# A change to a kernel

A Trainium2 kernel in raw Bass. Each change is traced through the code before it is run; then its result is given, and at the end why.

## The inputs

From the reference program:

~~~python
D_MODEL = 1024
BATCH = 1
SEQ = 512
DEPTH = 2
GRID_W = 64
CTX_LEN = 256
N_MIXERS = 2
N_CONV_LAYERS = (DEPTH + 1) // 2
N_ATTN_LAYERS = DEPTH // 2
CONV_WIDTH = 31
HEAD_DIM = 64
N_HEADS = D_MODEL // HEAD_DIM
N_KV_HEADS = N_HEADS // 4
GQA_GROUP = N_HEADS // N_KV_HEADS
QKV_DIM = (N_HEADS + 2 * N_KV_HEADS) * HEAD_DIM
WINDOW = 128
BLOCK = 128
ROPE_BASE = 10000.0
D_FF = 2816
FFN_CONV_WIDTH = 3
EPS = 1e-6
NEG = -1e30
DEPTH_2 = 1
MIX_WIDTH = D_MODEL
ATTN_HEADS = 6
ATTN_KV_HEADS = 2
ATTN_GROUP = ATTN_HEADS // ATTN_KV_HEADS
ATTN_WIDTH = ATTN_HEADS * HEAD_DIM
ATTN_KV_WIDTH = ATTN_KV_HEADS * HEAD_DIM
BLOCK_Q = 128
N_BUCKETS = 32
MAX_EXACT = N_BUCKETS // 2
MAX_DISTANCE = WINDOW
RWKV_HEADS = 6
RWKV_HEAD_DIM = 64
RWKV_WIDTH = RWKV_HEADS * RWKV_HEAD_DIM
D_DECAY_LORA = 32
D_AAA_LORA = 32
D_MV_LORA = 16
D_GATE_LORA = 64
RWKV_SHIFT_COLS = 3 * RWKV_WIDTH + D_DECAY_LORA + D_AAA_LORA + D_GATE_LORA
MEM_TOKENS = 256
MEM_HEADS = 4
CONV_WIDTH_2 = 3
def setup_inputs(seed=0):
    out = dict(first_inputs(seed))
    for name, value in second_inputs(seed + 1).items():
        if name != "x":
            out[name + "_2"] = value
    return out
def setup_inputs(seed=0):
    import zlib
    import numpy as np
    out = dict(_drawn_inputs(seed))
    spreads = {}
    factors = {'norm1_g': 3.09,
     'conv_b_pw1': 8.0,
     'conv_b_dw': 4.605,
     'conv_ln_g': 2.749,
     'conv_ln_b': 7.936,
     'conv_b_pw2': 4.519,
     'attn_sink': 64.0,
     'ffn_b_dw': 4.151,
     'attn_q_norm_2': 5.678,
     'attn_k_norm_2': 5.225,
     'attn_sinks_2': 41.488,
     'rwkv_w2_2': 8.394,
     'rwkv_k_k_2': 26.946,
     'rwkv_ln_b_2': 33.91,
     'mem_norm_g_2': 6.989,
     'mem_q_norm_2': 8.0,
     'mem_k_norm_2': 8.0,
     'conv_b_2': 11.91,
     'rel_bias_2': 4.381,
     'rwkv_a2_2': 3.026,
     'rwkv_k_a_2': 4.545,
     'rwkv_ln_w_2': 6.387,
     'ffn_norm_g_2': 2.743}
    for name, (base, spread) in spreads.items():
        noise = np.random.default_rng([zlib.crc32(name.encode()), seed]).standard_normal(out[name].shape)
        drawn = base * np.exp(spread * noise) if base else spread * noise
        out[name] = jnp.asarray(drawn.astype(out[name].dtype))
    for name, factor in factors.items():
        out[name] = (out[name] * factor).astype(out[name].dtype)
    return out
~~~

## The kernel

This version passes the check below. Parts that the changes do not touch are left out, as marked.

~~~python
from contextlib import ExitStack
import concourse.bass as bass
from concourse import mybir
import numpy as np
P = 128
D = 1024
KD = D // P
SEQ = 512
CTX = 256
TOK = SEQ + CTX
DFF = 2816
FT = DFF // P
HALF = FT // 2
HD = 64
# ... lines 15 to 31 left out
LEVELS = 6
def done(n):
    return n + LEAD
# ... lines 35 to 52 left out
STREAMS += [("qkv", 12, 8), ("wo", 8, 8)]
# ... lines 54 to 89 left out
    before = np.where(k >= q, 0.0, NEG).astype(np.float32)
    after = np.where(k <= q, 0.0, NEG).astype(np.float32)
# ... lines 92 to 116 left out
class Program:
    def __init__(self, nc, ctx, A):
# ... lines 119 to 125 left out
        def at(name, offset, shape, dt=F32):
            return nc.alloc_sbuf_tensor_at(name, [P] + shape, dt, offset=offset)
# ... lines 128 to 153 left out
        self.one = at("one", region(32), [8])
# ... lines 155 to 169 left out
        r_s = region(8 * TOK * 4)
        self.r_s = r_s
        assert self.top <= nc.sbuf_usable_end, (self.top, nc.sbuf_usable_end)
        ln = TOK * 4
        self.n_sq = at("n_sq", r_s, [2, TOK])
        self.n_t = at("n_t", r_s + 2 * ln, [2, TOK])
        self.n_y = at("n_y", r_s + 4 * ln, [2, TOK])
        self.f_a = at("f_a", r_s, [2, TOK])
        self.f_b = at("f_b", r_s + 2 * ln, [2, TOK])
        self.gate = at("gate", r_s + 6 * ln, [2, TOK])
        self.mod_t = at("mod_t", r_s + 6 * ln, [2, P])
        self.x_rows = at("x_rows", r_g, [6, D])
        self.p_rows = at("p_rows", r_g + 6 * D * 4, [PT, P])
        self.m_rows = at("m_rows", r_s + 12288, [2, D])
        self.rt = at("rt", r_s + 20480, [SEQ])
        self.rt0 = at("rt0", r_s + 11264, [SEQ])
# ... lines 186 to 196 left out
        ada_s = at("ada_s", r_s, [2, KD, 256])
# ... lines 198 to 204 left out
        self.cv = at("cv", r_g + KD * self.vw * 4, [KD, TOK])
        o = r_g
        def nxt(name, shape, dt=F32):
            nonlocal o
            t = at(name, o, shape, dt)
            o += int(np.prod(shape)) * 4
            return t
        self.kf = nxt("kf", [2 * SEQ + 2 * P])
        self.q2 = nxt("q2", [8, 2, SEQ], F32R)
        r_k = o
        self.k_hi = nxt("k_hi", [4, TOK], F32R)
        self.k_lo = nxt("k_lo", [4, TOK], F32R)
        self.fr = nxt("fr", [4 * P], F32R)
        self.nsk = nxt("nsk", [16])
        assert o <= r_g + 2 * HALF * TOK * 4, o - r_g
# ... lines 220 to 226 stand in the diff
        assert o <= r_s + 8 * ln
        o = r_s
        self.p2 = nxt("p2", [3, 264])
        self.pt2 = nxt("pt2", [2, 2 * 6 * P])
        assert o <= r_s + 16 * 1024
        o = r_s + 16 * 1024
        self.bias_lo = nxt("bias_lo", [6, 2 * P], F32R)
        k2_lo = [nxt("k2_lo0", [SEQ], F32R), at("k2_lo1", self.mod_rows_at, [SEQ], F32R)]
        self.k2_lo = k2_lo
        assert o <= r_s + 8 * ln
        o = r_g
        self.k2_hi = nxt("k2_hi", [2, SEQ], F32R)
        self.fr2 = nxt("fr2", [2 * P], F32R)
        assert o <= r_g + 2 * 640 * 4
        o = r_g + 2 * 640 * 4
# ... lines 242 to 257 left out
        self.tz = at("tz", r_s + 13312, [6, 2 * P])
        o = r_s
# ... lines 260 to 262 left out
        assert o <= r_s + 6 * 512 * 4
        o = r_s + 6 * 512 * 4
        self.ex = nxt("ex", [2, 3, SEQ])
        o = r_s
        self.m4 = nxt("m4", [2, 6, 512])
        assert o <= r_s + 8 * ln
# ... lines 269 to 284 left out
        self.at = at
        self.ps = ctx.enter_context(nc.psum_tensor("ps", [P, 4096], F32))
    def sem(self, name, counting=True):
        return self.ctx.enter_context(self.nc.semaphore(name))
# ... lines 289 to 302 left out
        full = 0
    for i in range(4 * full, n):
        yield i // 4, i % 4
def build(nc, A, out, stop=None):
    with ExitStack() as ctx:
        build_in(nc, ctx, A, out, stop)
def build_in(nc, ctx, A, out, stop):
    M = Program(nc, ctx, A)
    sem = M.sem
    ident, ones, head1 = M.kb[:, 0:P], M.kb[:, P:2 * P], M.kb[:, 2 * P:3 * P]
    s_kb = sem("s_kb", False)
    s_cst = sem("s_cst", False)
    s_rows = sem("s_rows", False)
    s_raw = [sem(f"s_raw{i}", False) for i in range(2)]
    s_ada = [sem(f"s_ada{i}", False) for i in range(ADA_FIRST)]
    s_mod = [sem(f"s_mod{i}", False) for i in range(4)]
# ... lines 319 to 324 stand in the diff
    lo_ready = sem("lo_ready")
    tile_done = sem("tile_done")
    evac = sem("evac")
    ada_used = sem("ada_used")
    start_t = sem("start_t")
    start_c = sem("start_c")
    zero_ready = sem("zero_ready")
    sc_ready = sem("sc_ready")
    mod_rows = sem("mod_rows")
    mod_t = sem("mod_t")
    mod_ready = sem("mod_ready")
    sq_ready = sem("sq_ready")
    sq_used = sem("sq_used")
    stat_ready = sem("stat_ready")
    rms_ready = sem("rms_ready")
    rstd_ready = sem("rstd_ready")
# ... lines 341 to 354 left out
    rest_t = sem("rest_t")
# ... lines 356 to 358 left out
    tap_done = sem("tap_done")
    pool_tap = sem("pool_tap")
    tap_prod = sem("tap_prod")
    cv_ready = sem("cv_ready")
    cv_cent = sem("cv_cent")
    diag_ready = sem("diag_ready")
    pe_taps = sem("pe_taps")
    ln_sd = sem("ln_sd")
    ln_rt = sem("ln_rt")
    ln_back = sem("ln_back")
    mu_ready = sem("mu_ready")
    mid_ready = sem("mid_ready")
    taps_ready = sem("taps_ready")
    silu_ready = sem("silu_ready")
    prod_ready = sem("prod_ready")
    ghi_ready = sem("ghi_ready")
# ... lines 375 to 381 stand in the diff
    att_s = sem("att_s")
    att_m = sem("att_m")
    att_p = sem("att_p")
    att_n = sem("att_n")
    att_t = sem("att_t")
    att_ea = sem("att_ea")
    att_ed = sem("att_ed")
    att_o = sem("att_o")
    att_h = sem("att_h")
    att_x = sem("att_x")
    fr_ready = sem("fr_ready")
    q_sum = sem("q_sum")
    q_hi = sem("q_hi")
    q_lo = sem("q_lo")
    k_lo = sem("k_lo")
# ... lines 397 to 399 left out
    order = ["start", "ada", "n10", "pw1", "ln", "pw2", "n20", "ffn0", "n11", "qkv", "attn", "wo",
# ... lines 401 to 403 left out
    streams_of = {"pw1": ["pw1"], "pw2": ["pw2"], "qkv": ["qkv"], "wo": ["wo"],
# ... lines 405 to 411 left out
    w_src = {"pw1": rows(A["conv_w_pw1"][0], 8), "pw2": rows(A["conv_w_pw2"][0], 8),
             "qkv": rows(A["attn_w_qkv"][0], 8), "wo": rows(A["attn_w_o"][0], 8),
# ... lines 414 to 429 left out
    def load_stream(sp, name):
        K, q0 = ROWS_OF[name], Q0[name]
        n, full = N_CHUNKS[name], N_CHUNKS[name] // 4
        def one(it, u):
# ... lines 434 to 437 left out
            sp.wait_ge(lo_ready, done(q0 + 4 * it + u - 1))
            sp.dma_start(M.raw[:, slot, 0:K * P].rearrange("p (k c) -> p k c", c=P),
                         w_src[name][:, :, bass.ds(c, P)]).then_inc(s_raw[slot], 16)
        if full >= 2 and name not in ("qkv", "w_in"):
# ... lines 442 to 446 left out
        for i in range(4 * full, n):
            if name == "qkv" and i == 2:
                sp.wait_ge(tile_done, done(Q0["qkv"]))
# ... lines 450 to 453 left out
    def low_stream(pool, name, first=0, last=None):
        K, q0 = ROWS_OF[name], Q0[name]
        n, full = N_CHUNKS[name], N_CHUNKS[name] // 4
        def one(it, u):
            slot = (q0 + u) % 2
            pool.wait_ge(hi_ready, done(q0 + 4 * it + u + 1))
            pool.tensor_tensor(M.w_lo[:, slot, 0:K * P], M.raw[:, slot, 0:K * P],
                               M.w_hi[:, slot, 0:K * P].bitcast(F32), ALU.subtract).then_inc(lo_ready, 1)
# ... lines 462 to 473 left out
    AFTER = {"up00": "n20", "qkv": "n11", "up10": "n21"}
    def low_rest(pool, name):
        K, q0 = ROWS_OF[name], Q0[name]
        for it, u in peeled_chunks(pool, N_CHUNKS[name]):
# ... lines 478 to 481 left out
            pool.tensor_tensor(M.w_lo[:, slot, 0:K * P], M.raw[:, slot, 0:K * P],
                               M.w_hi[:, slot, 0:K * P].bitcast(F32), ALU.subtract).then_inc(lo_ready, 1)
# ... lines 484 to 507 left out
    def tile_products(pe, name, u, t0, tn, k, at=None, ends=None):
# ... lines 509 to 513 left out
        at = t0 if at is None else at
# ... lines 515 to 519 left out
    def chunk_start(pe, name, it, u):
        q0 = Q0[name]
        pe.wait_ge(lo_ready, done(q0 + 4 * it + u + 1))
# ... lines 523 to 526 left out
    def products(pe, name, it, u, segs, from_g=0):
# ... lines 528 to 575 left out
        at = {"pw2": (2, 7), "down01": (0, 5), "wo": (0, 5)}[name]
# ... lines 577 to 618 left out
        for it, u in peeled_chunks(pe, N_CHUNKS[name]) if woven else chunks(pe, N_CHUNKS[name]):
# ... lines 620 to 626 left out
    def start_sp(sp):
        sp.dma_start(M.kb[:, :], A["k_base"]).then_inc(s_kb, 16)
        sp.wait_ge(zero_ready, done(1))
        for name, r in PARAM_ROWS:
            src = A[name]
            if name.endswith("norm_2") and r == 1:
                c = COL[name]
                for half in (0, 1):
                    sp.dma_start(M.p_rows[c % P:c % P + 1, c // P, half * HD:(half + 1) * HD], src)\
# ... lines 636 to 665 left out
    def pw1_sp(sp):
        def w(i):
# ... lines 668 to 670 left out
            if i >= 2:
                sp.wait_ge(lo_ready, done(q0 + i - 1))
# ... lines 673 to 719 left out
    def start_act(act):
# ... lines 721 to 729 left out
        act.wait_ge(zero_ready, done(2))
# ... lines 731 to 741 left out
        at = mods_at(g) + n % 4 // 2 * P
# ... lines 743 to 770 left out
    def group_act(act, g, layer, column):
# ... lines 772 to 774 left out
        rows_ = M.mod_rows[:, g % 4 * 256:(g % 4 + 1) * 256]
        act.activation(rows_, M.ps[:, mods_at(g):mods_at(g) + 256], ACT.Copy).then_inc(mod_rows, 1)
# ... lines 777 to 779 left out
        at = layer * 6 * D + column
        dst = mod_dram[:, at:at + 1024].rearrange("s (j q c) -> s q j c", j=2, q=4)
        for q in range(4):
            act.dma_start(dst[:, q, :, :], rows_[32 * q:32 * q + 2, :].rearrange("s (j c) -> s j c", j=2))\
# ... lines 784 to 791 left out
    def taps_pe(pe, j):
        pe.wait_ge(v_ready, done(j + 1))
        pe.wait_ge(diag_ready, done(j + 1))
# ... lines 795 to 858 left out
    NORM_Q = {"n10": 0, "ln": Q0["pw2"], "n20": Q0["up00"], "n11": Q0["qkv"], "n21": Q0["up10"]}
# ... lines 860 to 903 left out
    def square_act(act, name, n):
        before = sums_before(name)
# ... lines 906 to 912 left out
        if n == 0:
# ... lines 914 to 916 left out
            if name == "n21":
                act.wait_ge(att_x, done(16))
# ... lines 919 to 955 left out
        at = part_cols(norm, part)[0]
# ... lines 957 to 981 left out
    def half_low_dve(dve, norm, k):
# ... lines 983 to 985 left out
        dve.scalar_tensor_tensor(out=M.x_lo[:, k, t0:t1], in0=half_ps(norm, k), scalar=half_scale(norm, 0, k)[1],
                                 in1=M.x_hi[:, k, t0:t1].bitcast(F32), op0=ALU.add, op1=ALU.subtract).then_inc(half_x, 1)
# ... lines 988 to 1002 left out
    def rest_high_act(act, norm, k):
        t0, t1 = PARTS[norm][1]
        act.wait_ge(rest_t, done(8 * SPLIT.index(norm) + k + 1))
# ... lines 1006 to 1011 left out
    def rest_pool(pool, norm):
        t0, t1 = PARTS[norm][1]
        ni = SPLIT.index(norm)
        def low(k):
            pool.wait_ge(rest_y, done(8 * ni + k + 1))
            pool.tensor_tensor(M.x_lo[:, k, t0:t1], M.n_y[:, k % 2, t0:t1], M.x_hi[:, k, t0:t1].bitcast(F32),
                               ALU.subtract).then_inc(x_ready, 1)
        pool.wait_ge(rest_r, done(ni + 1))
        for k in range(KD):
            wait_h(pool, norm, k, 1)
            pool.tensor_tensor(rest_tile(norm, k), M.h[:, k, t0:t1], rest_root(norm), ALU.mult).then_inc(rest_t, 1)
# ... lines 1023 to 1102 left out
    mix_stat, mix_t, mix_sd = sem("mix_stat"), sem("mix_t"), sem("mix_sd")
    ffn2_stat, ffn2_sd = sem("ffn2_stat"), sem("ffn2_sd")
    scaled = sem("scaled")
# ... lines 1106 to 1123 left out
    def parts_dve(dve, X, k):
        t0, t1 = X.cols
        dve.wait_ge(X.high, done(k + 1))
        dve.scalar_tensor_tensor(out=X.lo[:, k, :], in0=M.h[:, k, t0:t1], scalar=X.gain(k),
                                 in1=X.hi[:, k, :].bitcast(F32), op0=ALU.mult, op1=ALU.subtract).then_inc(X.x, 1)
# ... lines 1129 to 1155 left out
    def mix_stats_act(act):
        act.wait_ge(mix_t, done(1))
# ... lines 1158 to 1163 left out
    def mix_stats_dve(dve):
# ... lines 1165 to 1167 left out
        dve.tensor_tensor(M.rt0[:, :], odd(3), M.rt0[:, :], ALU.add).then_inc(mix_t, 1)
# ... lines 1169 to 1212 left out
    def norm_dve(dve, name):
# ... lines 1214 to 1225 left out
        def low(k):
            dve.wait_ge(y_ready, done(8 * i + k + 1))
            dve.tensor_tensor(M.x_lo[:, k, 0:w], M.n_y[:, k % 2, 0:w], M.x_hi[:, k, 0:w].bitcast(F32),
                              ALU.subtract).then_inc(x_ready, 1)
# ... lines 1230 to 1235 left out
    def prime(eng, sems):
        for s_ in sems:
            eng.drain().then_inc(s_, LEAD)
# ... lines 1239 to 1250 left out
    h_count = {"start": "start", "ada": "start", "n10": "start", "pw1": "start", "ln": "start", "pw2": "pw2",
               "n20": "pw2", "ffn0": "down01", "n11": "down01", "qkv": "down01", "attn": "down01", "wo": "wo",
# ... lines 1253 to 1271 left out
    M.rows_out_t = rows_out
# ... lines 1273 to 1279 left out
    def pw1_dve(dve):
# ... lines 1281 to 1290 left out
        dve.wait_ge(zero_ready, done(3))
        gated(0)
        for j in range(8):
# ... lines 1294 to 1309 left out
            dve.wait_ge(pool_tap, done(SUMS * (j + 1)))
            dve.tensor_tensor(M.pair(j % 2), M.pc[:, j % 2, :], M.pair(j % 2), ALU.add).then_inc(tap_done, 1)
    SUMS = POOL_TAPS - 1
    def tap_act(act, j, n):
# ... lines 1314 to 1318 left out
        elif m >= PT_RING:
            act.wait_ge(pool_tap, done(m - PT_RING + 1))
# ... lines 1321 to 1323 left out
        for t0, t1, at in ((0, SEQ, VLAT), (SEQ, TOK, VCTX)):
            ins = act.activation(dst[:, t0:t1], M.vp[:, j % 3, at - PAD + tap:at - PAD + tap + t1 - t0], ACT.Identity,
                                 scale=M.prm[:, c:c + 1], bias=0.0)
        ins.then_inc(tap_prod, 1)
    def sum_pool(pool, j, n):
        m = SUMS * j + n - 1
        acc = M.pc[:, j % 2, :]
        pool.wait_ge(tap_prod, done(POOL_TAPS * j + n + 1))
        if n > 1:
            pool.wait_ge(pool_tap, done(m))
        pool.tensor_tensor(acc, acc, M.pt[:, m % PT_RING, :], ALU.add).then_inc(pool_tap, 1)
# ... lines 1335 to 1421 left out
    def diag_pool(pool, j):
# ... lines 1423 to 1427 left out
        ins.then_inc(diag_ready, 1)
# ... lines 1429 to 1498 left out
    def up_act(act, b, hf, w):
# ... lines 1500 to 1502 left out
        for i in range(2 * HALF):
# ... lines 1504 to 1510 left out
            if b == 2:
                act.wait_ge(scaled, done(g + (1 - 4 * HALF)))
# ... lines 1513 to 1524 left out
    def up_dve(dve, b, hf, w):
# ... lines 1526 to 1529 left out
        for it, u in chunks(dve, 2 * HALF):
            if b == 2:
# ... lines 1532 to 1534 left out
                if u % 2:
                    ins.then_inc(scaled, 1)
# ... lines 1537 to 1558 left out
            dve.tensor_tensor(g_lo[:, bass.ds(j, 1), 0:w], M.pair(pb, 0, w),
                              g_hi[:, bass.ds(j, 1), 0:w].bitcast(F32), ALU.subtract).then_inc(g_ready, 1)
            dve.drain().then_inc(evac, 2)
    def plain_high(act, name):
        for it, u in chunks(act, N_CHUNKS[name]):
# ... lines 1564 to 1609 left out
        def __init__(self, scores, nk, parts, place, at=0, sink=None):
# ... lines 1611 to 1643 left out
    def att_pe(pe, X, first=None):
# ... lines 1645 to 1652 left out
        def turn(u):
            x = X.units[u]
            pe.wait_ge(att_n, done(X.u0 + u + 1))
            for m, (k0, nk, _) in enumerate(x.parts):
                j = X.piece[u] + m
                if j >= 3:
# ... lines 1659 to 1661 left out
                    else:
                        pe.wait_ge(att_ed, done(X.ed0 + count))
# ... lines 1664 to 1667 left out
        def values(g, quarter):
            grp, e = X.groups[g], X.last[g]
            if quarter == 0:
                pe.wait_ge(att_ea, done(X.ea0 + X.brought_a[e]))
                pe.wait_ge(att_ed, done(X.ed0 + X.brought_d[e]))
                if g:
                    pe.wait_ge(att_x, done(X.g0 + g))
# ... lines 1675 to 1703 left out
    def att_dve(dve, X):
        n_u = len(X.units)
        def negated(u):
# ... lines 1707 to 1710 left out
            if x.sink:
                dve.tensor_scalar(M.sm_neg[:, b:b + 1], M.sm_max[:, b:b + 1], -SCALE, x.sink[1], ALU.mult, ALU.min)\
                    .then_inc(att_m, 1)
            else:
                dve.tensor_scalar(M.sm_neg[:, b:b + 1], M.sm_max[:, b:b + 1], -SCALE, None, ALU.mult).then_inc(att_m, 1)
        def inverse(u):
# ... lines 1717 to 1724 left out
            dve.tensor_scalar(p, p, M.sm_rd[:, b:b + 1], None, ALU.mult).then_inc(att_n, 1)
        def low(g):
            grp = X.groups[g]
            dve.wait_ge(att_h, done(X.g0 + g + 1))
            dve.tensor_tensor(grp.lo, grp.acc, grp.hi.bitcast(F32), ALU.subtract).then_inc(att_x, 1)
        for u in range(n_u + LOW):
# ... lines 1731 to 1734 left out
            if 0 <= u - OUT_D < n_u:
                bring_out(dve, dve.tensor_copy, X, u - OUT_D, "D", att_t, att_ed)
            for g in X.groups_at(u, LOW):
                low(g)
    def att_act(act, X):
        n_u = len(X.units)
        def exps(u):
            x, b = X.units[u], u % 4
            act.wait_ge(att_m, done(X.u0 + u + 1))
# ... lines 1744 to 1756 left out
        for u in range(n_u + LOW):
            if u < n_u:
                exps(u)
            if 0 <= u - OUT_A < n_u:
                bring_out(act, copy, X, u - OUT_A, "A", att_t, att_ea)
            for g in X.groups_at(u, HIGH):
                high_part(g)
    kf_cos, kf_sin = M.kf[:, 0:SEQ], M.kf[:, SEQ:2 * SEQ]
    kf_mask = 2 * SEQ
    def qkv_segs(it, u):
        return LAT if not isinstance(it, int) or 4 * it + u < 8 else BOTH
    QUARTERS = [slice(32 * i, 32 * i + 32) for i in range(4)]
    def rope_ps(n):
        return M.pair((Q0["qkv"] + n) % 4, SEQ, 2 * SEQ)
    def qkv_ps(n, t0=0, t1=SEQ):
# ... lines 1772 to 1778 stand in the diff
            act.wait_ge(q_sum, done(n + 1))
# ... lines 1780 to 1795 stand in the diff
                keys_high(2)
                keys_high(3)
# ... lines 1798 to 1807 stand in the diff
                act.activation(M.fr[:, 2 * P:4 * P], M.kf[:, kf_mask:kf_mask + 2 * P], ACT.Copy).then_inc(fr_ready, 1)
            if 2 <= n < 10:
                split(n - 2)
            if n == 9:
                keys_high(0)
                keys_high(1)
    def qkv_pe(pe):
        first_two_halves(pe, "qkv", "n11", 1)
        for n in range(12):
            if n >= 4:
                if n < 8:
                    pe.wait_ge(q_lo, done(n - 3))
                else:
                    pe.wait_ge(q_lo, done(min(n - 3, 8)))
            if n >= 12 - 2:
                pe.wait_ge(evac, done(Q0["qkv"] + n - 1))
            if n == 8:
                pe.wait_ge(x_ready, done(8 * (NN["n11"] + 1)))
            if n >= 2:
                products(pe, "qkv", n // 4, n % 4, qkv_segs(n // 4, n % 4))
            if n == 2:
                pe.wait_ge(half_sd, done(2 * SPLIT.index("n11") + 2))
            if n == 3:
                pe.wait_ge(rest_r, done(SPLIT.index("n11") + 1))
    def qkv_dve(dve):
        dve.wait_ge(s_kf, 16)
        def low(n):
            dve.wait_ge(q_hi, done(n + 1))
# ... lines 1836 to 1848 stand in the diff
            dve.wait_ge(rope_r, done(n + 1))
# ... lines 1850 to 1856 stand in the diff
            else:
                dve.tensor_tensor(M.k_[:, n - 8, 0:SEQ], rope_ps(n), M.gate[:, n % 2, 0:SEQ], ALU.add).then_inc(rope_c, 1)
            if n == 5:
# ... lines 1860 to 1867 stand in the diff
            for c in range(2):
                at = 2048 + t * 256 + c * P
                mm = pe.transpose(M.ps[:, at:at + P], M.v_[:, c, t * P:(t + 1) * P], ident)
        mm.then_inc(turn_t, 1)
    def values_turned_act(act):
        act.wait_ge(turn_t, done(1))
        act.activation(M.vt, M.ps[:, 2048:2048 + 1536].rearrange("p (t c) -> p t c", c=256), ACT.Copy).then_inc(turn_c, 1)
    def groups1():
        eye_r = M.fr[:, 0:P]
        before, after = M.fr[:, 2 * P:3 * P], M.fr[:, 3 * P:4 * P]
        out_ = []
        for g in range(4):
            for i in range(4):
                lo, hi = max(i - 1, 0), min(i + 1, 3)
                nb = (hi - lo + 1) * P
                nk = CTX + nb
                heads = []
                for r in range(4):
# ... lines 1886 to 1888 left out
                    scores = [(at, nb, q, M.k_hi[:, g, lo * P:(hi + 1) * P], True),
                              (at, nb, q, M.k_lo[:, g, lo * P:(hi + 1) * P], False)]
# ... lines 1891 to 1894 left out
                    scores += [(SEQ, CTX, q, M.k_hi[:, g, SEQ:TOK], True), (SEQ, CTX, q, M.k_lo[:, g, SEQ:TOK], False)]
                    def place(pt, r=r):
                        return pt.rearrange("p (t r k) -> p t r k", r=4, k=P)[:, :, r, :]
                    heads.append(Unit(scores, nk, [(0, nb, "A"), (nb, CTX, "A")], place, at,
                                      (M.sinks[:, h:h + 1], M.nsk[:, h:h + 1])))
                def products(pt, g=g, tiles=list(range(lo, hi + 1)) + [4, 5]):
                    pt4 = pt.rearrange("p (t r k) -> p t r k", r=4, k=P)
                    for n, t in enumerate(tiles):
                        for a in (0, 1):
                            yield (M.ps[a * HD:(a + 1) * HD, OUT_BANK * 512:OUT_BANK * 512 + 2 * P]
                                   .rearrange("p (c k) -> p c k", c=2),
                                   M.vt[:, t, g * HD:(g + 1) * HD], pt4[:, n, a::2, :], n == 0, n == len(tiles) - 1)
                t_ = slice(i * P, (i + 1) * P)
                out_.append(Group(heads, products,
                                  M.ps[:, OUT_BANK * 512:OUT_BANK * 512 + 2 * P].rearrange("p (c k) -> p c k", c=2),
                                  M.x_hi[:, 2 * g:2 * g + 2, t_], M.x_lo[:, 2 * g:2 * g + 2, t_]))
        return out_
    ATT1 = Attention(groups1(), M.p1, M.pt1, (0, 0, 0, 0, 0))
# ... lines 1913 to 1919 stand in the diff
        att_dve(dve, ATT1)
    def wo_dve(dve):
        q0 = Q0["wo"]
        def piece(n):
            m = PIECES[n][0]
            piece_dve(dve, "wo", n, M.mods[:, 48 + 16 + m, 0:1])
        for m in range(6):
            dve.wait_ge(tile_done, done(q0 + m + 1))
            o = M.h[:, m, 0:SEQ]
            dve.scalar_tensor_tensor(out=o, in0=M.pair((q0 + m) % 4, 0, SEQ), scalar=M.mods[:, 48 + 16 + m, 0:1],
                                     in1=o, op0=ALU.mult, op1=ALU.add).then_inc(evac, 1)
            dve.drain().then_inc(h_ready, 1)
            early_dve(dve, "wo", m)
        tail_dve(dve, "wo", piece)
    class Steps:
# ... lines 1935 to 1977 left out
    V_S = Steps("step_v", ["fr", "head6", "head7", "head0", "head1", "qlo0", "head2", "qlo1", "head3", "qlo2", "y7", "head4",
                           "y8", "head5", "qlo4", "y9", "qlo5", "y10", "mklo", "y11", "y12", "y13", "klo", "y14",
                           "y15", "y16", "blo"] + [f"z{n}" for n in N4]
                + ["rk0", "roots", "rk1", "kn0", "bonus0", "abc0", "rk2", "kn1", "bonus1", "abc1", "kn2", "bonus2", "abc2"]
                + ["ezs"]
                + [x for n in N4 for x in vector_steps(n)] + ["lo2", "var3", "yn3", "y33", "lo3"])
    P_S = Steps("step_p", [f"{x}{c}" for c in C3 for x in ("kk", "sq")] + [f"lv{e}{gr}{n}" for n in N4 for e in range(1, LEVELS) for gr in (0, 1)])
# ... lines 1985 to 2056 left out
        V_S.mark(dve.scalar_tensor_tensor(out=x if i in (3, 6, 7) else odd(r, w), in0=x, scalar=M.col(gain),
                                          in1=odd(r, w), op0=ALU.mult, op1=ALU.mult), f"head{i}")
    def q_a(i, rows_):
        return M.pj_r[rows_, i if i < 4 else 11 + i, :].rearrange("p (a b) -> p a b", a=2)
    def q_b(i, rows_):
        if i < 4:
            return M.h_r[rows_, 2 * i:2 * i + 2, SEQ:TOK]
        return M.x_hi[rows_, 2 * i - 4:2 * i - 2, SEQ:TOK]
    UP, LO = slice(0, HD), slice(HD, P)
    def q_ps(i, rows_):
        return odd(head_tile(i)[3])[rows_, :].rearrange("p (a b) -> p a b", a=2)
# ... lines 2068 to 2071 left out
    def q_low(dve, i):
        S_S.after(dve, f"qhi{i}")
        dve.tensor_tensor(q_a(i, LO), q_ps(i, UP), q_a(i, UP).bitcast(F32), ALU.subtract)
        V_S.mark(dve.tensor_tensor(q_b(i, UP), q_ps(i, LO), q_b(i, LO).bitcast(F32), ALU.subtract), f"qlo{i}")
# ... lines 2076 to 2178 left out
    def w_in_dve(dve):
# ... lines 2180 to 2194 left out
        for p in range(17):
# ... lines 2196 to 2203 left out
            if p == 0:
                S_S.after(dve, "fr")
                V_S.mark(dve.scalar_tensor_tensor(out=M.sk2[HD:P, :, :], in0=M.sinks[HD:P, 16:22].unsqueeze(2)
                                                  .to_broadcast([HD, 6, 2]), scalar=1.0 / (HD * SCALE),
                                                  in1=M.sk2[HD:P, :, :].bitcast(F32), op0=ALU.mult, op1=ALU.subtract), "fr")
# ... lines 2209 to 2214 left out
            if p == 10:
                S_S.after(dve, "mkhi")
                for b in (0, 1):
                    ins = dve.tensor_tensor(M.x_lo[:, 2 * b:2 * b + 2, SEQ:TOK], halves(odd(b)),
                                            M.x_hi[:, 2 * b:2 * b + 2, SEQ:TOK].bitcast(F32), ALU.subtract)
# ... lines 2220 to 2223 left out
            if p == 13:
                S_S.after(dve, "khi")
                for g in (0, 1):
                    ins = dve.tensor_tensor(M.k2_lo[g][:, :], odd(g), M.k2_hi[:, g, :].bitcast(F32), ALU.subtract)
                V_S.mark(ins, "klo")
            if p == 16:
                S_S.after(dve, "bhi")
                for n in range(3):
                    ins = dve.scalar_tensor_tensor(out=M.bias_lo[:, 2 * n:2 * n + 2, :], in0=halves(odd(BIAS_BANK[n])),
                                                   scalar=1.0 / SCALE, in1=M.bias[:, 2 * n:2 * n + 2, :].bitcast(F32),
                                                   op0=ALU.mult, op1=ALU.subtract)
                V_S.mark(ins, "blo")
        add_previous(16)
    def groups2():
        out_ = []
        for i in range(4):
# ... lines 2240 to 2242 left out
            for hh in range(6):
# ... lines 2244 to 2246 left out
                q = (q_a, q_b)[hh % 2](c, slice(0, P))[:, i // 2, i % 2 * P:(i % 2 + 1) * P]
# ... lines 2248 to 2264 left out
            t_ = slice(i * P, (i + 1) * P)
# ... lines 2266 to 2268 left out
        for hh in range(4):
            rows_ = slice(HD * (hh % 2), HD * (hh % 2) + HD)
            heads = []
            for i in range(4):
                def place(pt, i=i):
                    return pt[:, 0:8 * P].rearrange("p (t r k) -> p t r k", r=4, k=P)[:, :, i, :]
                q = (q_a, q_b)[hh % 2](4 + hh // 2, slice(0, P))[:, i // 2, i % 2 * P:(i % 2 + 1) * P]
                heads.append(Unit([(0, CTX, q, M.x_hi[:, hh, SEQ:TOK], True), (0, CTX, q, M.x_lo[:, hh, SEQ:TOK], False)],
                                  CTX, [(0, CTX, "AD"[i % 2])], place))
            def products(pt, hh=hh, rows_=rows_):
                for t in range(2):
                    yield (M.ps[rows_, OUT_BANK * 512:OUT_BANK * 512 + SEQ],
                           M.pj[:, 3, t * 256 + hh * HD:t * 256 + (hh + 1) * HD], pt[:, t * SEQ:(t + 1) * SEQ],
                           t == 0, t == 1)
            out_.append(Group(heads, products, M.ps[rows_, OUT_BANK * 512:OUT_BANK * 512 + SEQ],
                              M.x_hi[rows_, 6 + hh // 2, 0:SEQ], M.x_lo[rows_, 6 + hh // 2, 0:SEQ]))
# ... lines 2285 to 2299 left out
    def rw_pre_dve(dve):
# ... lines 2301 to 2303 left out
        P_S.after(dve, "sq2")
        def keys(c):
            S_S.after(dve, f"a{c}")
            dve.tensor_scalar(M.dd[:, :], a_t[c], 1.0, M.col("rwkv_k_a_2", c), ALU.subtract, ALU.mult)
# ... lines 2308 to 2343 left out
    def rw_pre_act(act):
# ... lines 2345 to 2364 left out
        def exps(c):
# ... lines 2366 to 2369 left out
            for n in N4:
                t = slice(n * P, (n + 1) * P)
# ... lines 2372 to 2389 left out
    def rw_pre_pe(pe):
        P_S.after(pe, "sq2")
# ... lines 2392 to 2398 left out
        pe.wait_ge(att_x, done(ATT2.after_all()[1]))
# ... lines 2400 to 2449 left out
    def head_rows(hh):
        return slice(HD * (hh % 2), HD * (hh % 2) + HD)
    def by_parity(hh):
        at = (6 + hh % 2) * 512 + (hh // 2) * HD
# ... lines 2454 to 2462 left out
    def level(eng, n, e, gr):
        hs = slice(3 * gr, 3 * gr + 3)
        return eng.tensor_tensor(M.lv[:, hs, :], M.m4[:, n % 2, hs, 0:HD],
                                 k_level(e).unsqueeze(1).to_broadcast([P, 3, HD]), ALU.mult)
    def rw_pre_pool(pool):
        pool.wait_ge(evac, done(Q0["w_out"]))
        for c in C3:
            P_S.mark(pool.tensor_scalar(M.kk[:, c, :], k_t[c], M.col("rwkv_k_k_2", c), zero_col, ALU.mult, ALU.add), f"kk{c}")
            P_S.after(pool, f"kk{c}")
            P_S.mark(pool.tensor_tensor(M.kk_sq[:, c, :], M.kk[:, c, :], M.kk[:, c, :], ALU.mult), f"sq{c}")
    def rw_pool(pool):
        for n in N4:
            for e in range(1, LEVELS):
                for gr in (0, 1):
# ... lines 2477 to 2480 left out
                    P_S.mark(level(pool, n, e, gr), f"lv{e}{gr}{n}")
    HALVES = (slice(0, HD), slice(HD, P))
    def rw_pe(pe):
        def mats(n):
            t = slice(n * P, (n + 1) * P)
            t0, t1 = slice(n * P, n * P + HD), slice(n * P + HD, (n + 1) * P)
# ... lines 2487 to 2512 left out
        def level_times_inv(n, e, gr, hs):
            P_S.after(pe, f"lv{e}{gr}{n}")
# ... lines 2515 to 2532 left out
        def tokens(n, q_):
            t = slice(n * P, (n + 1) * P)
# ... lines 2535 to 2542 left out
        def x0(n, half):
            b = HALVES[half]
            if half == 0:
# ... lines 2546 to 2550 left out
            t = slice(n * P + half * HD, n * P + half * HD + HD)
            for c in C3:
                pair_ = (2 * c, 2 * c + 1)
                for hh in pair_:
                    mm = pe.matmul(by_parity(hh)[b, :], M.m4[:, n % 2, hh, 2 * P + half * HD:2 * P + half * HD + HD],
                                   M.tok[:, 2, hh * HD:(hh + 1) * HD], start=True, stop=(n == 0 and half == 0))
                for hh in pair_ if n else ():
                    r = head_rows(hh)
                    mm = pe.matmul(by_parity(hh)[b, :], kk_t[c][r, t], M.z[r, c, :], start=False, stop=(half == 0))
                for hh in pair_ if half else ():
                    mm = pe.matmul(by_parity(hh)[b, :], M.m4[:, n % 2, hh, HD:P],
                                   M.u[:, hh * HD:(hh + 1) * HD], start=False, stop=True)
            T_S.mark(mm, f"x0{'ab'[half]}{n}")
        def u(n, half):
            b = HALVES[half]
            S_S.after(pe, f"x0{'ab'[half]}{n}")
# ... lines 2567 to 2569 left out
            T_S.mark(mm, f"u{'ab'[half]}{n}")
# ... lines 2571 to 2583 left out
        def y(n):
            S_S.after(pe, f"ub{n}")
            t = slice(n * P, (n + 1) * P)
# ... lines 2587 to 2629 left out
        for half in (0, 1):
            x0(3, half)
            u(3, half)
# ... lines 2633 to 2650 left out
    def rw_act(act):
        def x0(n, half):
            b = HALVES[half]
            T_S.after(act, f"x0{'ab'[half]}{n}")
            for p in (0, 1):
                ins = act.activation(of_parity(M.x0[b, :], p), heads(bank(6 + p, 192)[b, :]), ACT.Copy)
            S_S.mark(ins, f"x0{'ab'[half]}{n}")
        def u(n, half):
            b = HALVES[half]
            T_S.after(act, f"u{'ab'[half]}{n}")
            S_S.mark(act.activation(M.u[b, :], bank(6)[b, :], ACT.Copy), f"u{'ab'[half]}{n}")
# ... lines 2662 to 2697 left out
        for half in (0, 1):
            x0(3, half)
            u(3, half)
        for step in (deviation, turned, high_part):
            step(3)
    def rw_dve(dve):
        eye3 = k_eye.unsqueeze(1).to_broadcast([P, 3, HD])
        def masked(n, gr):
            hs = slice(3 * gr, 3 * gr + 3)
# ... lines 2707 to 2712 left out
        def inv_start(n, gr):
            hs = slice(3 * gr, 3 * gr + 3)
# ... lines 2715 to 2719 left out
        def inv_sums(n, e, gr):
            hs = slice(3 * gr, 3 * gr + 3)
# ... lines 2722 to 2767 left out
        def low_part(n):
            S_S.after(dve, f"hi{n}")
            V_S.mark(dve.tensor_tensor(M.x_lo[:, 3:6, n * P:(n + 1) * P], M.y1[:, :, :],
                                       M.x_hi[:, 3:6, n * P:(n + 1) * P].bitcast(F32), ALU.subtract), f"lo{n}")
        of_last = {3: (variance,), 4: (normed, state), 5: (gated,)}
        for n in N4:
            if n == 0:
                S_S.after(dve, "zero")
            if n == 1:
                dve.wait_ge(zero_ready, done(4))
# ... lines 2778 to 2803 left out
            dve.tensor_tensor(o, M.pair((q0 + m) % 4, 0, SEQ), o, ALU.add).then_inc(evac, 1)
            dve.drain().then_inc(h_ready, 1)
            early_dve(dve, "w_out", m)
        early_dve(dve, "w_out", 8)
    M.n_param_dma = count_param_dmas()
    block = ctx.enter_context(nc.Block())
    @block.sync
    def _(sp):
        prime(sp, [])
        start_sp(sp)
        ada_first_load(sp, range(ADA_BY_ACT, ADA_FIRST))
        for name in used_streams:
            if name == "pw1":
                pw1_sp(sp)
            else:
                load_stream(sp, name)
# ... lines 2820 to 2826 stand in the diff
        pool.memset(M.one[:, 2:3], 0.0)
        pool.memset(M.one[:, 3:4], EPS * EPS)
        pool.memset(M.one[:, 4:8], 0.0)
        pool.memset(M.pick6[:, :], 0.0)
        pool.drain()
        pool.memset(M.pick6[:, 5:6], 1.0)
        pool.memset(M.pick[:, :], 0.0)
        pool.drain()
        pool.memset(M.pick[:, 3:4], 1.0)
        pool.drain().then_inc(zero_ready, 1)
        pool.memset(M.sc32[:, :, :], 0.0).then_inc(zero_ready, 1)
        pool.wait_ge(start_c, done(3 + KD))
        pool.memset(M.vp[:, :, :], 0.0).then_inc(zero_ready, 1)
        for name in used_streams:
            if name in AFTER:
# ... lines 2842 to 2847 stand in the diff
                rw_pre_pool(pool)
                V_S.after(pool, "abc2")
                pool.memset(M.u[:, :], 0.0)
                pool.memset(M.m4[:, 1, :, :], 0.0).then_inc(zero_ready, 1)
                rw_pool(pool)
                low_stream(pool, name, 2, 8)
                continue
            if name == "pw1":
                pw1_pool(pool)
            elif name != "pw2":
                low_stream(pool, name)
    @block.scalar
    def _(act):
        prime(act, [mod_rows, hi_ready, start_c, sc_ready, sq_ready, rms_ready, ln_sd, half_sd, half_y, rest_r, rest_y, y_ready, gate_ready, cv_ready,
                    mid_ready, silu_ready, ghi_ready, f_res, mem_ready, MIX.high, MIX.sq, MEMO.high, MEMO.sq, FFN2.high, FFN2.sq, mix_sd,
                    ffn2_sd, turn_c, rope_r, fr_ready, q_hi, att_p, att_ea, att_h, S_S.sem])
        rows_load(act)
        ada_first_load(act, range(ADA_BY_ACT))
        act.wait_ge(zero_ready, done(1))
        start_act(act)
        for st in order:
# ... lines 2869 to 2889 left out
            if st == "qkv":
# ... lines 2891 to 2902 left out
    def _(pe):
        prime(pe, [ln_back, half_tile, half_stat, half_back, pe_taps, mod_t, tile_done, ada_used, start_t, stat_ready, mu_ready, mem_t, out_t, mix_stat, ffn2_stat, turn_t, att_s, att_t, att_o, T_S.sem])
        start_pe(pe)
        for st in order:
# ... lines 2907 to 2928 left out
            if st == "qkv":
                qkv_pe(pe)
            if st == "attn":
                attn_pe(pe)
            if st == "wo":
                pe.wait_ge(att_x, done(16))
                stream_pe(pe, "wo", lambda it, u: LAT)
            if st in ("ffn0", "ffn1", "ffn2"):
                b, segs = int(st[3]), BOTH if st == "ffn0" else LAT
                for hf in (0, 1):
                    stream_pe(pe, f"up{b}{hf}", lambda it, u: segs, norm=None if hf else ["n20", "n21", FFN2][b],
                              between=(lambda: ffn2_stats_pe(pe)) if b == 2 else None)
                    if (b, hf) == (1, 1):
                        down11_pe(pe)
                    else:
                        stream_pe(pe, f"down{b}{hf}", lambda it, u: segs, from_g=HALF * (2 * b + hf + 1))
        finish_pe(pe)
    @block.vector
# ... lines 2947 to 2953 stand in the diff
            if st == "ln":
                mean_dve(dve)
            if st in NN and st not in SPLIT:
                norm_dve(dve, st)
            if st == "w_in":
                w_in_dve(dve)
            if st == "mixers":
                att_dve(dve, ATT2)
                rw_pre_dve(dve)
                rw_dve(dve)
            if st == "w_out":
                w_out_dve(dve)
            if st == "pw1":
                pw1_dve(dve)
                ada_rest_dve(dve)
            if st == "pw2":
                pw2_dve(dve)
            if st == "qkv":
# ... lines 2972 to 3007 left out
~~~

## The check

Each version is built for the chip and then run in the instruction-level simulator with its race detector on. The run must end, and the outputs must be finite and agree with the reference within bounds. A version can fail by a data race, a semaphore race, a deadlock, NaN or inf, wrong values, a read of memory that it has not written, or a refusal by the build. The simulator fills memory that was never written with NaN and refuses most reads of bytes that still belong to an earlier tile.

## Change 1, to the kernel above

~~~diff
--- before.py
+++ after.py
@@ -220,7 +220,6 @@
         self.v_ = at("v_", r_s + 2 * ln, [2, TOK])
         self.k_ = at("k_", r_s + 4 * ln, [2, TOK])
         self.vt = at("vt", r_x + KD * TOK * 4, [KD, TOK])[:, 0:6, SEQ:TOK]
-        self.qs = at("qs", r_s, [2, SEQ])
         o = self.mod_rows_at
         self.p1 = nxt("p1", [3, 648])
         self.pt1 = nxt("pt1", [2, 5 * 4 * P])
@@ -319,6 +318,7 @@
     s_modt = sem("s_modt", False)
     s_ring = [sem(f"s_ring{i}", False) for i in range(4)]
     s_kf = sem("s_kf", False)
+    s_kd = sem("s_kd", False)
     s_mem = sem("s_mem", False)
     s_out = sem("s_out", False)
     hi_ready = sem("hi_ready")
@@ -375,7 +375,6 @@
     g_ready = sem("g_ready")
     f_res = sem("f_res")
     rope_r = sem("rope_r")
-    rope_u = sem("rope_u")
     rope_c = sem("rope_c")
     turn_t = sem("turn_t")
     turn_c = sem("turn_c")
@@ -1772,7 +1771,6 @@
         return M.pair((Q0["qkv"] + n) % 4, t0, t1)
     def key_rows(g):
         return slice(HD * (g % 2), HD * (g % 2) + HD)
-    BOTH_ROWS = (slice(0, HD), slice(HD, P))
     def qkv_act(act):
         q0 = Q0["qkv"]
         def split(n):
@@ -1780,16 +1778,17 @@
             act.activation(M.q2[0:HD, n, 0, :], rope_ps(n)[0:HD, :], ACT.Copy)
             act.activation(M.q2[HD:P, n, 1, :], rope_ps(n)[HD:P, :], ACT.Copy).then_inc(q_hi, 1)
         def crossed(n):
-            if n >= 2:
-                act.wait_ge(rope_u, done(n - 1))
             a, b = QUARTERS[0:2]
-            act.activation(M.qs[a, n % 2, :], qkv_ps(n)[b, :], ACT.Copy)
-            act.activation(M.qs[b, n % 2, :], qkv_ps(n)[a, :], ACT.Copy).then_inc(rope_r, 1)
+            act.activation(rope_ps(n)[a, :], qkv_ps(n)[b, :], ACT.Copy)
+            act.activation(rope_ps(n)[b, :], qkv_ps(n)[a, :], ACT.Copy).then_inc(rope_r, 1)
         def keys_high(g):
             act.wait_ge(rope_c, done(g // 2 + 1))
-            for half in BOTH_ROWS:
-                ins = act.activation(M.k_hi[half, g, :], M.k_[key_rows(g), g // 2, :], ACT.Copy)
-            ins.then_inc(turn_c, 1)
+            act.activation(M.k_hi[key_rows(g), g, :], M.k_[key_rows(g), g // 2, :], ACT.Copy).then_inc(turn_c, 1)
+        def keys_doubled(g):
+            act.wait_ge(turn_c, done(g + 1))
+            act.wait_ge(k_lo, done(g + 1))
+            for k in (M.k_hi, M.k_lo):
+                act.dma_start(k[key_rows(g + 1), g, :].bitcast(F32), k[key_rows(g), g, :].bitcast(F32)).then_inc(s_kd, 16)
         for n in range(12):
             high(act, "qkv", n // 4, n % 4)
             if n == 10:
@@ -1798,10 +1797,14 @@
             act.wait_ge(tile_done, done(q0 + n + 1))
             if 8 <= n < 10:
                 act.activation(M.k_[:, n - 8, SEQ:TOK], qkv_ps(n, SEQ, TOK), ACT.Copy)
+                act.drain()
             if n < 10:
                 crossed(n)
             else:
                 act.activation(M.v_[:, n % 2, :], qkv_ps(n, 0, TOK), ACT.Copy).then_inc(evac, 1)
+            if n == 10:
+                for g in range(4):
+                    keys_doubled(g)
             if n == 4:
                 act.wait_ge(s_kf, 16)
                 act.activation(M.fr[:, 0:2 * P], M.kb[:, 0:2 * P], ACT.Copy)
@@ -1836,13 +1839,6 @@
             dve.tensor_tensor(M.q2[HD:P, n, 0, :], rope_ps(n)[0:HD, :], M.q2[0:HD, n, 0, :].bitcast(F32), ALU.subtract)
             dve.tensor_tensor(M.q2[0:HD, n, 1, :], rope_ps(n)[HD:P, :], M.q2[HD:P, n, 1, :].bitcast(F32),
                               ALU.subtract).then_inc(q_lo, 1)
-        def keys_low(g):
-            dve.wait_ge(turn_c, done(g + 1))
-            rows_ = key_rows(g)
-            for half in BOTH_ROWS:
-                ins = dve.tensor_tensor(M.k_lo[half, g, :], M.k_[rows_, g // 2, :], M.k_hi[rows_, g, :].bitcast(F32),
-                                        ALU.subtract)
-            ins.then_inc(k_lo, 1)
         for n in range(10):
             a, b = QUARTERS[2:4]
             ps = qkv_ps(n)
@@ -1850,7 +1846,7 @@
             dve.tensor_tensor(M.gate[:, n % 2, 0:SEQ], ps, kf_cos, ALU.mult)
             dve.tensor_tensor(rope_ps(n)[a, :], ps[b, :], kf_sin[b, :], ALU.mult)
             dve.tensor_tensor(rope_ps(n)[b, :], ps[a, :], kf_sin[a, :], ALU.mult)
-            dve.tensor_tensor(rope_ps(n)[0:HD, :], M.qs[0:HD, n % 2, :], kf_sin[0:HD, :], ALU.mult).then_inc(rope_u, 1)
+            dve.tensor_tensor(rope_ps(n)[0:HD, :], rope_ps(n)[0:HD, :], kf_sin[0:HD, :], ALU.mult)
             dve.drain().then_inc(evac, 1)
             if n < 8:
                 dve.tensor_tensor(rope_ps(n), rope_ps(n), M.gate[:, n % 2, 0:SEQ], ALU.add).then_inc(q_sum, 1)
@@ -1860,8 +1856,14 @@
                 dve.tensor_scalar(M.nsk[:, :], M.sinks[:, 0:16], -1.0, None, ALU.mult).then_inc(fr_ready, 1)
             if 1 <= n <= 8:
                 low(n - 1)
+    def keys_pool(pool):
         for g in range(4):
-            keys_low(g)
+            rows_ = key_rows(g)
+            pool.wait_ge(turn_c, done(g + 1))
+            pool.drain()
+            pool.tensor_tensor(M.k_lo[rows_, g, :], M.k_[rows_, g // 2, :], M.k_hi[rows_, g, :].bitcast(F32),
+                               ALU.subtract).then_inc(k_lo, 1)
+        pool.drain()
     def values_turned_pe(pe):
         pe.wait_ge(evac, done(Q0["wo"]))
         for t in range(6):
@@ -1913,7 +1915,7 @@
     def attn_pe(pe):
         pe.wait_ge(fr_ready, done(2))
         pe.wait_ge(q_lo, done(8))
-        pe.wait_ge(k_lo, done(4))
+        pe.wait_ge(s_kd, 8 * 16)
         att_pe(pe, ATT1, lambda: values_turned_pe(pe))
     def attn_dve(dve):
         dve.wait_ge(fr_ready, done(2))
@@ -2820,7 +2822,7 @@
         finish_sp(sp)
     @block.gpsimd
     def _(pool):
-        prime(pool, [rest_t, P_S.sem, lo_ready, zero_ready, diag_ready, pool_tap, tap_prod])
+        prime(pool, [k_lo, rest_t, P_S.sem, lo_ready, zero_ready, diag_ready, pool_tap, tap_prod])
         pool.memset(M.p_rows[:, PT - 1, :], 0.0)
         pool.memset(M.one[:, 0:1], EPS)
         pool.memset(M.one[:, 1:2], GN_EPS)
@@ -2842,6 +2844,8 @@
                 low_stream(pool, name, 0, 2)
                 rest_pool(pool, AFTER[name])
                 low_rest(pool, name)
+                if name == "qkv":
+                    keys_pool(pool)
                 continue
             if name == "w_out":
                 low_stream(pool, name, 0, 2)
@@ -2947,7 +2951,7 @@
     def _(dve):
         prime(dve, [ln_rt, half_h, half_rt, half_t, half_x, sq_used, evac, mod_ready, rstd_ready, t_ready, x_ready, h_ready, v_ready, tap_done, cv_cent,
                     taps_ready, prod_ready, g_ready, out_c, MIX.x, MIX.sum, MEMO.x, MEMO.sum, FFN2.x, FFN2.sum,
-                    mix_t, scaled, rope_u, rope_c, q_sum, q_lo, k_lo, att_m, att_n, att_ed, att_x, V_S.sem])
+                    mix_t, scaled, rope_c, q_sum, q_lo, att_m, att_n, att_ed, att_x, V_S.sem])
         dve.wait_ge(start_c, done(3 + KD))
         dve.drain().then_inc(h_ready, 8)
         for st in order:
~~~

### Trace

1. The hunks, in the diff's order.
 - `self.qs` (`r_s`, [2, SEQ]) is removed.
 - `s_kd` is added as a non-counting semaphore, and `rope_u` is removed.
 - `BOTH_ROWS` is removed. `crossed` now writes `rope_ps(n)` rows 0:32 and 32:64 (PSUM) instead of `qs`, with no `rope_u` wait.
 - `keys_high` writes only `key_rows(g)` of `k_hi`.
 - `keys_doubled(g)` is new: ACT waits `turn_c` and `k_lo`, then issues two DMAs on `s_kd`.
 - In the ACT loop, `act.drain()` is added for n = 8, 9 and the four `keys_doubled` calls are added at n = 10.
 - On DVE, `keys_low` is removed and the last rope product is in place on `rope_ps(n)[0:HD]`.
 - `keys_pool` is new on Pool, called after `low_rest(pool, name)` for "qkv".
 - `attn_pe` waits `s_kd` at 128 instead of `k_lo`.
 - The prime of `k_lo` moves from DVE to Pool, and `rope_u` leaves the DVE prime.

2. Does the ACT write into `rope_ps(n)` meet another reader or writer? `rope_ps(n)` is columns 512:1024 of pair `(Q0["qkv"] + n) % 4`, and `qkv_ps(n)` is columns 0:512.
 - At n = 4 the pair was last used by n = 0. PE waits `q_lo, done(1)` before products(4), `low(0)` gives that increment, and ACT waits `tile_done, done(q0 + n + 1)`.
 - At n = 9 PE has waited `q_lo, done(6)`, which covers `low(5)`, the previous user.
 - `low(n)` itself waits `q_hi`, so the ACT `split` reads are covered too.
 - For n = 0 to 3 the earlier owner of the second bank is the norm of n11, whose column placement is left out. DVE wrote the same banks there before, after the same `rope_r`.

3. Does DVE collide with ACT in that bank? The line `dve.wait_ge(rope_r, done(n + 1))` stands ahead of all of DVE's accesses to tile n. The increment is on the second of the two copies, and the Trainium skill's PSUM page says that ScalarE's queue is strict FIFO. DVE working on n while ACT crosses n + 1 is in another pair. No bank × quadrant is shared.

4. Are the new operands legal? The ACT copy reads and writes fp32 PSUM. The DVE product has one PSUM input, `rope_ps(n)[0:HD]`, and one SBUF input, `kf_sin[0:HD]`; in and out have the same access pattern. The later `q_sum` addition takes `rope_ps(n)` and `M.gate`, again one PSUM input.

5. For n = 8 and 9, ACT first copies `qkv_ps(n, SEQ, TOK)` into `k_`, and `crossed(n)` then overwrites rows 0:64 of those columns. The added `act.drain()` lies between the read and the write.
 - DVE's writes to rows 64:128 come after `rope_r`, which follows that drain. The context keys are saved first.

6. What lost its waits with `rope_u`? Its only printed waiter was `act.wait_ge(rope_u, done(n - 1))`, which protected `qs`. `qs` has no remaining printed use. Both prime lists are consistent: `k_lo` is now incremented only by Pool and primed by Pool.

7. `keys_pool` operands: `M.k_lo[rows_, g, :]`, `M.k_[rows_, g // 2, :]` and `M.k_hi[rows_, g, :]` are all in SBUF on one partition half, so Pool touches no PSUM.
 - For g = 0: rows 0:64, `k_[.., 0]`. For g = 3: rows 64:128, `k_[.., 1]`.
 - The `turn_c, done(g + 1)` wait orders `k_hi`. `k_` columns 0:SEQ come from DVE, and ACT's `rope_c` wait precedes `turn_c`, so these are ordered transitively.

8. The DMAs: `k[key_rows(g + 1), g, :]` receives `k[key_rows(g), g, :]`. For g = 0 rows 64:128 receive 0:64; for g = 1 rows 0:64 receive 64:128. Source and destination are disjoint and both are bitcast to F32, so there is no cast. Eight DMAs of 16 make 128, which equals `8 * 16` in `attn_pe`. Waiting for the total means all of them have landed.

9. Where does ACT wait for `k_lo`, and what has ACT given Pool by then? The ACT loop is `for n in range(12)`, each trip opening with `high(act, "qkv", n // 4, n % 4)`.
 - At n = 0, `high` of chunk 0 runs. At n = 9, `high` of chunk 9 runs, then `keys_high(0)` and `keys_high(1)`.
 - At n = 10: `high` of chunk 10, `keys_high(2)`, `keys_high(3)`, the wait on `tile_done` of tile 10, the copy to `v_`, and then `keys_doubled(0)`, whose second line is `act.wait_ge(k_lo, done(g + 1))`, that is `done(1)`.
 - `high` of chunk 11 comes only in trip n = 11, after this wait in ACT's program.

10. What does Pool need to reach the first `k_lo` increment? For "qkv" it runs `low_stream(pool, name, 0, 2)`, `rest_pool`, `low_rest(pool, name)`, and only then `keys_pool(pool)`.
 - `STREAMS += [("qkv", 12, 8)]` gives 12 chunks, and `low_rest` iterates `peeled_chunks(pool, N_CHUNKS[name])`. The generator's tail is `for i in range(4 * full, n)`, so chunk 11 is included.
 - For each chunk Pool subtracts `M.w_hi[:, slot, ..]` from `M.raw`. The wait in `low_stream` is `pool.wait_ge(hi_ready, done(q0 + 4 * it + u + 1))`; the matching lines in `low_rest` (478 to 481) are left out.
 - The low part of chunk 11 cannot be formed before its high part, so a `hi_ready` count of q0 + 12 is needed.

11. Could another instruction supply that count? `hi_ready` is primed by ACT, and the loop passes chunk 11 to `high` exactly once, at n = 11. The body of `high` is left out, but its arguments name the chunk. No printed line runs ahead.
 - PE at n = 10 does not break the circle: tile 10 needs chunk 10's low, which Pool can supply, so ACT really reaches `keys_doubled(0)`.
 - Then ACT waits for `k_lo` from `keys_pool`, Pool waits in chunk 11 of `low_rest` for `hi_ready` from ACT, and PE waits for `lo_ready` of chunk 11. The cycle has no outside supplier.

12. The remaining place is the end of `keys_pool`. Its `pool.drain()` sits before the next stream, and that stream is never reached.

13. Weighing: the PSUM rewrite, the DMA counts and the row halves close on printed lines. The cycle of steps 9 to 11 holds on every schedule, because both waits sit in fixed engine programs. Only `high` running one chunk ahead, or `low_rest` skipping its last chunk, would undo it, and the printed lines point against both. The forecast is a hang during the qkv stage, with ACT in trip 10 and Pool on chunk 11.

Verdict before the run: it deadlocks (chance of passing: 4 in 100).

### Result

The version passed the check. It also gave the right result on a Trainium2 chip.

## Why change 1 passed

A near version failed with a data race:

~~~text
RaceCondition: Serialization hazard (Pool instruction with Q7 core 4 reading SBUF partitions 64-79 then Pool instruction with Q7 core 0 reading SBUF partitions 64-79): the earlier instruction is Pool instruction #225 and engine Pool is only synchronized with Pool instructions through #223 when the current instruction issues; two Q7 cores both reading, or both writing, the same 16 SBUF partitions at the same time can corrupt data and hang the Pool engine (seen on trn2 hardware). Make the Pool engine wait for the earlier instruction's completion before it issues the current one.
Earlier instruction:
[cut]
~~~

From that version to this one:

~~~diff
--- before.py
+++ after.py
@@ -1861,6 +1861,8 @@
             rows_ = key_rows(g)
             pool.wait_ge(turn_c, done(g + 1))
+            pool.drain()
             pool.tensor_tensor(M.k_lo[rows_, g, :], M.k_[rows_, g // 2, :], M.k_hi[rows_, g, :].bitcast(F32),
                                ALU.subtract).then_inc(k_lo, 1)
+        pool.drain()
     def values_turned_pe(pe):
         pe.wait_ge(evac, done(Q0["wo"]))
~~~

The delicate place is `keys_pool`, where Pool operands start at partition 64. The rule comes from the message: two Q7 cores both reading, or both writing, the same 16 partitions at once is a hazard. The Trainium skill's GPSIMD page adds that consecutive Pool instructions are no barrier between cores.

Cores count from the operand's start partition. A full-width subtract gives partitions 64-79 to core 4; with `rows_` equal to 64:128 (g = 1 and g = 3) they go to core 0. The near version, without the drains, failed on exactly that: core 4 reading 64-79 in #225, then core 0. The message as printed does not name the lines. Likely the pair is the last full-width subtract of `low_rest` and the g = 1 subtract, since the g = 0 operand covers only 64 partitions and so has no core 4. The wait on `turn_c` concerns ACT's increment and does not wait for Pool's own earlier instruction.

`pool.drain()` before each subtract makes Pool finish first. The closing `pool.drain()` separates g = 3 from later full-width Pool work; no run of a version lacking only that drain is shown. In the earlier kernel these subtractions were `dve.tensor_tensor`, so no Q7 core took part.

The trace in hindsight. Steps 9, 11 and 13 went wrong. Steps 9 and 11 read `high(act, "qkv", n // 4, n % 4)` as splitting exactly chunk n in trip n, and step 13 called the cycle certain on every schedule and forecast a hang. Step 10 stands: Pool does need chunk 11's high part before `keys_pool`. The version ran to its end, so chunk 11's `hi_ready` must come before ACT blocks on `k_lo`; likely the high parts run ahead of the trips. The printed hint is that Pool runs `low_stream(pool, name, 0, 2)` before `rest_pool`, which separates the first two chunks from the rest; that should have kept the verdict open.

Step 7 checked memory and row halves but not which Q7 core serves them, and did not visit the `pool.drain()` in the loop. Step 12 dismissed the closing drain as leading to a stream never reached, which is false. The alternating `key_rows(g)` starts beside full-width subtracts showed why both drains matter. The supposed hang, the only fault that the trace forecast, is absent from the passing version.

To carry over. When work moves to Pool with operands that start at partition 64, compare the Q7 core of each 16-partition group with the neighbouring full-width Pool instructions and look for a drain or completion wait at both edges.
